# A change to a kernel

A Trainium2 kernel in Tile for eight cores. Each change is traced through the code before it is run; then its result is given, and at the end why.

## The inputs

From the reference program:

~~~python
D_MODEL = 1024
BATCH = 1
SEQ = 512
DEPTH = 2
SB_HEADS = 8
SB_HEAD_DIM = 64
SB_WIDTH = SB_HEADS * SB_HEAD_DIM
DIFF_HEADS = 4
DIFF_QK_DIM = 64
DIFF_V_DIM = 2 * DIFF_QK_DIM
DIFF_QK_WIDTH = DIFF_HEADS * 2 * DIFF_QK_DIM
DIFF_V_WIDTH = DIFF_HEADS * DIFF_V_DIM
ROPE_THETA = 500000.0
ROT_DIM = DIFF_QK_DIM // 4
Q_BLOCK = 128
IN_COLS = 3 * SB_WIDTH + 2 * DIFF_QK_WIDTH + DIFF_V_WIDTH + 2 * D_MODEL
PEER_HEADS = 8
PEER_N_KEYS = 128
PEER_N_EXPERTS = PEER_N_KEYS * PEER_N_KEYS
PEER_TOPK = 16
PEER_QUERY_DIM = 256
PEER_HALF_DIM = PEER_QUERY_DIM // 2
PEER_CHUNK = 128
NORM_EPS = 1e-6
kernel_name = "hybrid_sb_diffattn_peer_adaln"
_drawn_inputs = setup_float32
def setup_float32(seed: int = 0) -> dict:
    key = jax.random.key(0)
    ks = jax.random.split(key, 20)
    f32 = jnp.float32
    D = D_MODEL
    nrm = lambda k, shape, s: jax.random.normal(k, shape, f32) * s
    return {
        "x": nrm(ks[0], (BATCH, SEQ, D), 1.0),
        "c": nrm(ks[1], (BATCH, D), 1.0),
        "norm1_g": 1.0 + nrm(ks[2], (DEPTH, D), 0.02),
        "norm2_g": 1.0 + nrm(ks[3], (DEPTH, D), 0.02),
        "ada_w": nrm(ks[4], (DEPTH, D, 6 * D), 0.5 * D ** -0.5),
        "ada_b": nrm(ks[5], (DEPTH, 6 * D), 0.02),
        "w_in": nrm(ks[6], (DEPTH, D, IN_COLS), D ** -0.5),
        "gate_b": nrm(ks[7], (DEPTH, 2 * D), 0.02),
        "diff_lambda": nrm(ks[8], (DEPTH, 4, DIFF_QK_DIM), 0.1),
        "diff_subln_g": 1.0 + nrm(ks[9], (DEPTH, DIFF_V_DIM), 0.02),
        "w_branch_sb": nrm(ks[10], (DEPTH, SB_WIDTH, D), SB_WIDTH ** -0.5),
        "w_branch_diff": nrm(ks[11], (DEPTH, DIFF_V_WIDTH, D), DIFF_V_WIDTH ** -0.5),
        "w_out": nrm(ks[12], (DEPTH, D, D), D ** -0.5),
        "peer_wq": nrm(ks[13], (DEPTH, D, PEER_HEADS * PEER_QUERY_DIM), D ** -0.5),
        "peer_subkeys": nrm(ks[14], (DEPTH, PEER_HEADS, 2, PEER_N_KEYS, PEER_HALF_DIM), PEER_HALF_DIM ** -0.5),
        "peer_u": nrm(ks[15], (DEPTH, PEER_N_EXPERTS, D), D ** -0.5),
        "peer_v": nrm(ks[16], (DEPTH, PEER_N_EXPERTS, D), 1.0),
        "final_g": 1.0 + nrm(ks[17], (D,), 0.02),
    }
def setup_float32(seed=0):
    import zlib
    import numpy as np
    out = dict(_drawn_inputs(seed))
    spreads = {}
    factors = {'gate_b': 4.031, 'diff_subln_g': 3.279, 'final_g': 2.872}
    for name, (base, spread) in spreads.items():
        noise = np.random.default_rng([zlib.crc32(name.encode()), seed]).standard_normal(out[name].shape)
        drawn = base * np.exp(spread * noise) if base else spread * noise
        out[name] = __import__('jax').numpy.asarray(drawn.astype(out[name].dtype))
    for name, factor in factors.items():
        out[name] = (out[name] * factor).astype(out[name].dtype)
    return out
def setup_inputs():
    return {k: jnp.asarray(v).astype(jnp.bfloat16) for k, v in setup_float32(0).items()}
~~~

## The kernel

This version passes the check below. Parts that the changes do not touch are left out, as marked.

~~~python
import math
import numpy as np
import ml_dtypes
import concourse.bass as bass
from concourse import mybir
from concourse.kernels.custom_comms.mesh import tile_mesh_allgather_device, tile_mesh_alltoall_device
F32 = mybir.dt.float32
BF = mybir.dt.bfloat16
FH = mybir.dt.float16
I32 = mybir.dt.int32
ACT = mybir.ActivationFunctionType
ALU = mybir.AluOpType
AX = mybir.AxisListType
GROUPS = [list(range(8))]
EIGHT = ("core_a", "core_b", "hbm")
EPS = 1e-6
NEG = -1e30
def input_shard_spec():
    return {
        "x": (None, EIGHT, None),
        "c": (None, EIGHT),
        "ada_w": (None, EIGHT, None),
        "peer_wq": (None, None, EIGHT),
        "peer_subkeys": (None, EIGHT, None, None, None),
        "peer_u": (None, EIGHT, None),
        "peer_v": (None, EIGHT, None),
    }
# ... lines 28 to 43 left out
    sel = np.zeros((2, 128, 64))
# ... lines 45 to 60 left out
    code = [16 * a + b for a, b in pairs]
    assert len(code) == 54
    ii = np.broadcast_to(np.concatenate([np.arange(128), np.array(code), np.zeros(10)]).astype(np.int32)[None, :],
                         (128, 192)).copy()
    iox = np.broadcast_to(np.repeat(np.arange(128), 16)[None, :], (128, 2048)).astype(np.float16).copy()
    return cb, sel.astype(bf), cs, ii, iox
def kernel(tc, ins, outs):
# ... lines 68 to 70 left out
    sel_d = nc.inline_tensor(sel_np, name="c_sel")
    cs_d = nc.inline_tensor(cs_np, name="c_cs")
    ii_d = nc.inline_tensor(ii_np, name="c_ii")
    iox_d = nc.inline_tensor(iox_np, name="c_iox")
    pid = nc.sync.partition_id()
# ... lines 76 to 81 left out
    ):
        def ps(name, shape=(128, 512), dtype=F32, tag="ps"):
            return pp.tile(list(shape), dtype, name=name, tag=tag, bufs={"ps": 4, "pa": 2, "pg": 2}[tag])
        def after(later, earlier):
            tc.add_manual_dep(later.ins, earlier.ins.name,
                              mybir.DependencyInfo(mybir.DependencyClass.Sync, mybir.DependencyReason.DATA),
                              reason="bulk load behind exchange")
        def order(later, earlier):
            if earlier is not None:
                tc.add_manual_dep(later.ins, earlier.ins.name,
                                  mybir.DependencyInfo(mybir.DependencyClass.NoSync, mybir.DependencyReason.DATA),
                                  reason="program order")
        turn = [0]
        def stream():
            turn[0] += 1
            return f"s{turn[0] % 3}"
        def allgather(out, in_):
            tile_mesh_allgather_device(tc, out, in_, "R p f -> S p R f", replica_groups=GROUPS, stream=stream())
        def alltoall(out, in_):
            tile_mesh_alltoall_device(tc, out, in_, replica_groups=GROUPS, stream=stream())
        hist, flight = [], []
        def bulk(out, in_, gate=None, window=2.5):
            d = nc.sync.dma_start(out=out, in_=in_)
            if gate is not None:
                after(d, gate)
            if hist:
                order(d, hist[-1])
            hist.append(d)
            flight.append(2.0 * math.prod(out.shape) / 3.3e5 * (2 if out.shape[-1] < 256 else 1))
            ahead, j = 0.0, len(hist) - 2
            while j >= 0 and ahead + flight[j] < window:
                ahead += flight[j]
                j -= 1
            if j >= 0:
                after(d, hist[j])
            return d
        mms = []
        def pe(r):
            if mms:
                order(r, mms[-1])
            mms.append(r)
            return r
        def mm(*a, **k):
            return pe(nc.tensor.matmul(*a, **k))
        def transpose(*a):
            return pe(nc.tensor.transpose(*a))
        awA = ap.tile([128, 2048], BF, name="awA", tag="c0")
        nc.scalar.dma_start(out=awA[:], in_=ins["ada_w"][0, :, 0:2048])
        nc.scalar.preload_act_table_set("natural_log_exp_and_others")
        ccol = cp.tile([128, 1], BF, name="ccol")
        nc.sync.dma_start(out=ccol[:], in_=ins["c"][:, :].rearrange("o p -> p o"))
        cb = cp.tile([128, 10, 128], BF, name="cb")
        rows = cp.tile([32, 128], BF, name="rows")
        rows1 = cp.tile([16, 128], BF, name="rows1")
        xrow = tp.tile([64, 1024], BF, name="xrow", tag="f2k", bufs=4)
        nc.sync.dma_start(out=xrow[:], in_=ins["x"][0, :, :])
        nc.sync.dma_start(out=cb[:, 0:2, :], in_=cb_d[:, 0:256].rearrange("p (a b) -> p a b", a=2))
        arow = tp.tile([96, 128], BF, name="arow", bufs=1)
# ... lines 140 to 143 left out
        def add_rows(key, ap_):
            nonlocal off
            n = ap_.shape[0]
            bulk(rows[off:off + n, :], ap_)
            prow[key] = 16 + off
            off += n
        ident, ones, nones, negtri, keep_sb, mask_sb, mask_df, iota, swap, ones128 = (cb[:, k, :] for k in range(10))
        epsc = cp.tile([128, 1], F32, name="epsc")
        nc.vector.memset(epsc[:], EPS)
        onec = cp.tile([128, 1], F32, name="onec")
        nc.vector.memset(onec[:], 1.0)
        cact = cp.tile([128, 1], FH, name="cact")
        ce = tp.tile([128, 1], F32, name="ce")
# ... lines 157 to 162 left out
        sixty = cp.tile([128, 1], F32, name="sixty")
        nc.vector.memset(sixty[:], 60.0)
        cols = cp.tile([128, 64], F32, name="cols")
        def col(key, k=0, n=1):
            o = prow[key] + k
            return cols[:, o:o + n]
        modv = [cp.tile([128, 48], F32, name=f"modv{l}") for l in range(2)]
        adab = cp.tile([128, 96], F32, name="adab")
        gsh = {}
        mloc_op = []
        def ada_mm(l, t0, chunks):
            ps_m = ps("ps_m")
            t = 0
            for aw in chunks:
                for j in range(aw.shape[1] // 128):
                    mm(ps_m[:, t:t + 1], aw[:, j * 128:(j + 1) * 128], cact[:], start=True, stop=True)
                    t += 1
            mloc = cp.tile([128, t], F32, name=f"mloc{l}{t0}")
            mloc_op.append(nc.vector.tensor_copy(mloc[:], ps_m[:, 0:t]))
            mg = tp.tile([128, 8, t], F32, name="mpart", tag="f2k", bufs=4)
            allgather(mg[:], mloc[:])
            return l, t0, t, mg
        def ada_sum(l, t0, t, mg, behind=None):
            parts = [(l, t0, 0, t)] if t <= 48 else [(l, t0, 0, 48), (0, 40, 48, t)]
            for l_, t0, a, b in parts:
                n_ = t0 + b - a
                o = modv[l_][:, t0:n_]
                order(nc.vector.tensor_reduce(o, mg[:, :, a:b].rearrange("p r t -> p t r"), AX.X, ALU.add), behind)
                nc.vector.tensor_tensor(o, o, adab[:, 48 * l_ + t0:48 * l_ + n_], ALU.add)
        def mod(l, which):
            return modv[l][:, which * 8:(which + 1) * 8]
        def mod_gs(l, n):
            g_ = cp.tile([128, 8], F32, name=f"gs{l}{n}")
            r_ = nc.vector.scalar_tensor_tensor(g_[:], mod(l, 1 + 3 * n), 1.0, col(f"n{n + 1}", 8 * l, 8), ALU.add, ALU.mult)
            gsh[l, n] = g_[:], mod(l, 3 * n)
            return r_
# ... lines 199 to 202 left out
        xT = cp.tile([128, 8, 64], F32, name="xT", tag="xres", bufs=3)
        sqx = tp.tile([128, 8, 64], BF, name="sqx", tag="f1k", bufs=2)
# ... lines 205 to 211 left out
        def row_consts():
            ps_q = ps("ps_rowb", (128, 8, 128), BF)
            transpose(ps_q[:, 0, 0:off], rows[0:off, :], ident[0:off, 0:off])
            nc.scalar.activation(cols[:, 16:16 + off], ps_q[:, 0, 0:off], ACT.Copy)
        gbrow = tp.tile([4, 128], BF, name="gbrow", bufs=1)
        gbc = cp.tile([128, 4], F32, name="gbc")
        def load_gb(gate):
            for l in range(2):
                bulk(gbrow[2 * l:2 * l + 2, :], ins["gate_b"][l, :].rearrange("(b c) -> b c", b=2)[:, bass.ds(pid * 128, 128)], gate)
        def gb_consts():
            pgb = ps("ps_gb", (128, 8, 128), BF)
            transpose(pgb[:, 0, 0:4], gbrow[:], ident[0:4, 0:4])
            nc.vector.tensor_scalar(gbc[:], pgb[:, 0, 0:4], 60.0, None, ALU.add)
        identh = cp.tile([128, 128], FH, name="identh")
        W = {}
        def load_w1(l, gate=None, part=8):
            w1 = wp.tile([128, 8, 704], BF, name="w1")
            wi = ins["w_in"][l, :, :]
            pieces = [(pid * 64 + 1536, 128, 64), (pid * 64 + 2048, 192, 64), (pid * 64, 0, 64), (pid * 64 + 512, 64, 64),
                      (pid * 64 + 1024, 512, 64), ((pid // 2) * 128 + 2560, 576, 128),
                      (pid * 128 + 3072, 256, 128), (pid * 128 + 4096, 384, 128)]
            for j, (so, do, n) in enumerate(pieces):
                if j == part:
                    W["w1g", l] = (w1, wi, pieces[4:])
                    break
                bulk(w1[:, :, do:do + n], wi[:, bass.ds(so, n)].rearrange("(k p) c -> p k c", p=128), gate)
            W["w1", l] = w1
        def load_q(l, gate=None):
            wq = wp.tile([128, 8, 256], BF, name="wq")
            skr = tp.tile([128, 2, 128], BF, name="skr")
            for a in range(2):
                bulk(wq[:, 4 * a:4 * a + 4, :], ins["peer_wq"][l, 512 * a:512 * a + 512, :].rearrange("(k p) c -> p k c", p=128), gate)
            bulk(skr[:], ins["peer_subkeys"][l, 0, :, :, :].rearrange("c n d -> n c d"), gate)
            W["wq", l] = wq
            W["skr", l] = skr
        def load_post(l, gate):
            wbs = wp.tile([64, 8, 1024], BF, name="wbs", tag="wA")
            wbd = wp.tile([128, 4, 1024], BF, name="wbd", tag="c0")
            wo = wp.tile([128, 8, 1024], BF, name="wo", tag="wB")
            if l == 0:
                W["lp"] = tp.tile([128, 2, 4, 64], BF, name="lp", tag="f1k", bufs=2)
                bulk(W["lp"][:], ins["diff_lambda"][:, :, :].flatten().unsqueeze(0).broadcast_to([128, 512])
                     .rearrange("p (l a d) -> p l a d", l=2, a=4), gate, 4.0)
            for a in range(2):
                bulk(wbs[:, 4 * a:4 * a + 4, :], ins["w_branch_sb"][l, 256 * a:256 * a + 256, :]
                     .rearrange("(h p) c -> p h c", p=64), gate, 4.0)
            for a in range(2):
                bulk(wbd[:, 2 * a:2 * a + 2, :], ins["w_branch_diff"][l, 256 * a:256 * a + 256, :]
                     .rearrange("(h p) c -> p h c", p=128), gate, 4.0)
            if l == 0:
                W["awB"] = awB = ap.tile([128, 3072], BF, name="awB", tag="c1")
                for a in range(3):
                    bulk(awB[:, 1024 * a:1024 * a + 1024], ins["ada_w"][0, :, 2048 + 1024 * a:3072 + 1024 * a], window=4.0)
            W["post", l] = wbs, wbd, wo
            load_wo(l, range(2))
            if l == 1:
                load_wo(1, range(2, 4))
        def load_wo(l, pieces, gate=None):
            for a in pieces:
                bulk(W["post", l][2][:, 2 * a:2 * a + 2, :], ins["w_out"][l, 256 * a:256 * a + 256, :]
                     .rearrange("(h p) c -> p h c", p=128), gate)
        def load_v(l, gate):
            vs = [wp.tile([128, 8, 1024], BF, name="vA", tag="wA"), wp.tile([128, 8, 1024], BF, name="vB", tag="wB")]
            for a in range(8):
                bulk(vs[a // 4][:, 2 * (a % 4):2 * (a % 4) + 2, :],
                     ins["peer_v"][l, 256 * a:256 * a + 256, :].rearrange("(i p) d -> p i d", p=128), gate)
            W["v", l] = vs
        def load_u(l, idx, gate=None):
            for i in idx:
                us = wp.tile([128, 1024], BF, name=f"u{i}")
                bulk(us[:], ins["peer_u"][l, i * 128:(i + 1) * 128, :], gate)
                W.setdefault(("u", l), []).append(us)
        def u_tr(l, idx, engs="avavvavav", behind=None, tags=("pa", "pg", "pa", "ps", "ps", "ps", "pg", "pa", "pg")):
            for n_, i in enumerate(idx):
                us = W["u", l][i]
                pu = ps("ps_u", (128, 8, 128), BF, tag=tags[n_ % len(tags)])
                for k in range(8):
                    transpose(pu[:, k, :], us[:, k * 128:(k + 1) * 128], ident)
                if engs[n_ % len(engs)] == "a":
                    nc.scalar.activation(us[:], pu[:].rearrange("p k e -> p (k e)"), ACT.Copy)
                else:
                    order(nc.vector.tensor_copy(us[:], pu[:].rearrange("p k e -> p (k e)")), behind)
        def u_pre(l, i):
            us = W["u", l][i]
            pu = ps("ps_u", (128, 8, 128), BF, tag="pg")
            for k in range(8):
                transpose(pu[:, k, :], us[:, k * 128:(k + 1) * 128], ident)
            return lambda behind: order(nc.scalar.activation(us[:], pu[:].rearrange("p k e -> p (k e)"), ACT.Copy), behind)
        cs = cp.tile([128, 2, 512], FH, name="cs")
        bulk(cb[:, 2:10, :], cb_d[:, 256:1280].rearrange("p (a b) -> p a b", a=8))
        bulk(cs[:], cs_d[:, :].rearrange("p (a b) -> p a b", a=2))
        load_w1(0, mloc_op[0], 4)
        nlam = cp.tile([128, 2], F32, name="nlam")
        subg = cp.tile([128, 2], F32, name="subg")
        ii = cp.tile([128, 192], I32, name="ii")
        sel = cp.tile([128, 64], BF, name="sel")
        iox = cp.tile([128, 128, 16], FH, name="iox")
        def late_consts():
            bulk(ii[:], ii_d[:, :])
            bulk(sel[:], sel_d[bass.ds(pid % 2, 1), :, :].rearrange("o p t -> (o p) t"))
        def lam_consts(lp):
            lpp = tp.tile([128, 2, 2, 64], F32, name="lpp", tag="f2k", bufs=4)
            lps = cp.tile([128, 2, 2], F32, name="lps")
            for l in range(2):
                nc.vector.tensor_tensor(lpp[:, l], lp[:, l, 0::2, :], lp[:, l, 1::2, :], ALU.mult)
            nc.vector.tensor_reduce(lps[:], lpp[:], AX.X, ALU.add)
            nc.scalar.activation(lps[:], lps[:], ACT.Exp)
            for l in range(2):
                li = 0.8 - 0.6 * math.exp(-0.3 * l)
                nc.vector.scalar_tensor_tensor(nlam[:, l:l + 1], lps[:, l, 1:2], -li, lps[:, l, 0:1], ALU.add, ALU.subtract)
                nc.vector.tensor_scalar(subg[:, l:l + 1], col("sub", l), 1.0 - li, None, ALU.mult)
        def rms_scale(src, out):
            nc.scalar.activation(out, src, ACT.Ln, bias=epsc[:])
            return nc.scalar.activation(out, out, ACT.Exp, scale=-0.5)
        def new_H(name):
            return ap.tile([128, 2, 8, 8, 32], FH, name=f"H{name}", tag="H")
        def send_H(H, h, hb):
            allgather(H[:, h].rearrange("p r k t -> p r (k t)"), hb[:].rearrange("p k t -> p (k t)"))
        def finish_norm(l, n, h, xg, rs, H, behind=None):
            hb = tp.tile([128, 8, 32], FH, name="hb", bufs=2)
            order(nc.vector.tensor_tensor(xg, xg, rs.unsqueeze(1).broadcast_to([128, 8, 32]), ALU.mult), behind)
            r_ = nc.vector.tensor_tensor(hb[:], xg, gsh[l, n][1].unsqueeze(2).broadcast_to([128, 8, 32]), ALU.add)
            send_H(H, h, hb)
            return r_
# ... lines 336 to 340 left out
        rs = tp.tile([128, 64], F32, name="rs1", bufs=1)
# ... lines 342 to 345 left out
        xn = tp.tile([128, 8, 64], F32, name="xnf", tag="f2k", bufs=4)
        hb_op = None
        for h in range(2):
            hs = slice(32 * h, 32 * h + 32)
            r_ = (nc.gpsimd if h else nc.vector).tensor_tensor(xn[:, :, hs], xT[:, :, hs], rs[:, hs].unsqueeze(1).broadcast_to([128, 8, 32]), ALU.mult)
            if h == 0:
                order(r_, gs_op)
            hb = tp.tile([128, 8, 32], FH, name="hb", bufs=2)
            order(nc.vector.tensor_tensor(xn[:, :, hs], xn[:, :, hs], gs.unsqueeze(2).broadcast_to([128, 8, 32]), ALU.mult), hb_op)
            hb_op = nc.vector.tensor_tensor(hb[:], xn[:, :, hs], sh.unsqueeze(2).broadcast_to([128, 8, 32]), ALU.add)
            send_H(H1, h, hb)
        order(nc.vector.tensor_copy(identh[:], ident), hb_op)
        w1_, wi_, pieces_ = W["w1g", 0]
        for so, do, n in pieces_[0:2]:
            bulk(w1_[:, :, do:do + n], wi_[:, bass.ds(so, n)].rearrange("(k p) c -> p k c", p=128), hb_op)
        add_rows("n2", ins["norm2_g"][:, :].rearrange("l (k p) -> (l k) p", p=128))
        add_rows("fg", ins["final_g"][:].rearrange("(k p) -> k p", p=128))
        add_rows("sub", ins["diff_subln_g"][:, :])
        def warm_up(n):
            warm = ps("ps_warm")
            for k in range(n):
                mm(warm[:, 0:256], ident, cb[:, 0:2, :].rearrange("p a b -> p (a b)"), start=True, stop=True)
        def halves(p_, w_, c0, H):
            out_ = []
            for h in range(2):
                for k in range(8):
                    out_.append(mm(p_[:].rearrange("p (r h t) -> p h r t", r=8, h=2)[:, h], w_[:, k, c0:c0 + 128],
                                   H[:, h, :, k, :], start=(k == 0), stop=(k == 7)))
            return out_
        warm_up(24)
        for l in range(2):
            w1 = W["w1", l]
            def proj(name, c0, ks=range(8), p_=None, tag="ps"):
                p_ = p_ or ps(name, tag=tag)
                for k in ks:
                    mm(p_[:].rearrange("p (r h t) -> p h r t", r=8, h=2), w1[:, k, c0:c0 + 128],
                       H1[:, :, :, k, :], start=(k == 0), stop=(k == 7))
                return p_
            arena = ap.tile([128, 8192], FH, name="arena", tag="bigA")
            Hall = ap.tile([128, 4, 8, 2, 2, 32], FH, name="Hall", tag="b0")
            arena2 = ap.tile([128, 2048], FH, name="arena2", tag="b1")
# ... lines 387 to 390 left out
            def at(p, n):
                nonlocal aoff
                v_ = arena[0:p, aoff:aoff + n]
                aoff += n
                return v_
            pqk = ps("ps_dqk")
            first = halves(pqk, w1, 128, H1)
            qkb = tp.tile([128, 512], FH, name="qkb", tag="f1k", bufs=2)
            nc.scalar.activation(qkb[:], pqk[:], ACT.Copy)
            pqk = proj("ps_sqk", 0)
            sq_ = at(64, 512)
            sk_ = at(64, 512)
            sb_op = None
            for hs in (slice(256, 512), slice(0, 256)):
                sb_op = nc.vector.tensor_scalar(sq_[:, hs], pqk[0:64, hs], 0.125, None, ALU.mult)
                nc.scalar.activation(sk_[:, hs], pqk[64:128, hs], ACT.Copy)
            for m in range(4):
                for r in range(2):
                    nc.gpsimd.tensor_copy(
                        Hall[:, m, :, r, :, :].rearrange("p k h t -> p h k t"), H1[:, :, 2 * m + r, :, :])
            if l == 0:
                for so, do, n in pieces_[2:]:
                    bulk(w1_[:, :, do:do + n], wi_[:, bass.ds(so, n)].rearrange("(k p) c -> p k c", p=128), first[0])
                load_gb(first[0])
            load_post(l, first[0])
            psw = ps("ps_sw")
            mm(psw[:], swap, qkb[:], start=True, stop=True)
            t1 = tp.tile([128, 512], F32, name="t1", tag="f2k", bufs=4)
            t2 = tp.tile([128, 512], F32, name="t2", tag="f2k", bufs=4)
# ... lines 420 to 426 left out
            def vproj(m):
                p_ = ps("ps_v")
                for k in range(8):
                    mm(p_[:, 0:192], Hall[:, m, k].rearrange("p r h t -> p (r h t)"), w1[:, k, 512:704],
                       start=(k == 0), stop=(k == 7))
                nc.vector.tensor_copy(vv[:, m, :], p_[:, 0:192])
            vproj(0)
            sps = [None] * 4
            for grp in ((3, 2), (1,), (0,)):
# ... lines 436 to 441 left out
                ab = tp.tile([128, 512], F32, name="ab", tag="f2k", bufs=4)
                if grp == (0,):
                    nc.vector.tensor_scalar(ab[:, 0:o_], z[:, 0:o_], 60.0, None, ALU.min)
                else:
                    nc.scalar.activation(ab[:, 0:o_], z[:, 0:o_], ACT.Abs)
                nc.scalar.activation(ab[:, 0:o_], ab[:, 0:o_], ACT.Exp, scale=1.0 if grp == (0,) else -1.0)
                nc.scalar.activation(ab[:, 0:o_], ab[:, 0:o_], ACT.Ln, bias=onec[:])
                spg = at(128, o_)
                if grp == (0,):
                    nc.vector.tensor_tensor(spg, z[:, 0:o_], ab[:, 0:o_], ALU.max)
                else:
                    nc.vector.scalar_tensor_tensor(spg, z[:, 0:o_], 0.0, ab[:, 0:o_], ALU.max, ALU.add)
                o_ = 0
# ... lines 455 to 462 left out
            for qt in range(4):
                n = 128 * (qt + 1)
                s_ = ps("ps_s", tag="ps" if qt >= 2 else "pa")
                mm(s_[:, 0:n], dq[:, qt * 128:n], dk[:, 0:n], start=True, stop=False)
                mm(s_[:, qt * 128:n], ident, mask_df, start=False, stop=True)
                mx = tp.tile([128, 4], F32, name="mx", bufs=4)
                nc.vector.tensor_reduce(mx[:, 0:1], s_[:, 0:n], AX.X, ALU.min)
                p_ = at(128, n) if qt < 3 else tp.tile([128, 512], FH, name="pexp", bufs=1)
# ... lines 471 to 474 left out
                if qt == 1:
# ... lines 476 to 479 left out
                    def gate_pre(b, p_, behind=None):
                        ge = tp.tile([128, 512], F32, name="ge", tag="f2k", bufs=4)
                        r_ = nc.scalar.activation(ge[:], p_[:], ACT.Relu, bias=gbc[:, 2 * l + b:2 * l + b + 1])
                        order(r_, behind)
                        ges.append(ge)
                        return r_
                    grecv = ap.tile([128, 2, 8, 64], FH, name="grecv")
                    def gate_act(b, behind):
                        ge = ges[b]
                        order(nc.scalar.activation(ge[:], ge[:], ACT.Exp, scale=-1.0, bias=sixty[:]), behind)
                        nc.scalar.activation(ge[:], ge[:], ACT.Ln, bias=onec[:])
                    def gate_fin(b, behind=None):
                        order(nc.scalar.activation(gsend[:, b], ges[b][:].rearrange("p (r t) -> p r t", r=8), ACT.Exp, scale=-1.0), behind)
                    def gate_send(b):
                        alltoall(grecv[:, b], gsend[:, b])
# ... lines 495 to 499 left out
            def sbw(grp):
                a = ps("ps_a")
                o_ = 0
                for k in grp:
                    n = 512 - 128 * k
                    a_ = a[:, o_:o_ + n]
                    o_ += n
                    mm(a_, sk_[:, k * 128:(k + 1) * 128], sq_[:, k * 128:512], start=(k == grp[0]), stop=False)
                    mm(a_, negtri, sps[k], start=False, stop=False)
                    for k2 in range(k + 1, 4):
# ... lines 510 to 520 left out
            def ptr(qt):
                pt_ = ps("ps_pt", (128, 8, 128), FH, tag="pg")
                for k in range(qt + 1):
                    transpose(pt_[:, k, :], pes[qt][:, k * 128:(k + 1) * 128], identh[:])
                nc.vector.tensor_copy(pT[:, 0:qt + 1, qt * 128:qt * 128 + 128], pt_[:, 0:qt + 1, :])
# ... lines 526 to 536 left out
            ysb = ps("ps_ysb")
            yd = ps("ps_yd")
            for k in range(4):
                mm(yd[:, k * 128:512], vv[:, k, 64:192], pT[:, k, k * 128:512], start=(k == 0), stop=(k == 3))
            for k in range(4):
                mm(ysb[0:64, k * 128:512], vv[:, k, 0:64], wws[k], start=(k == 0), stop=(k == 3))
            gate_act(0, pe_op)
            gate_fin(0)
            nc.vector.tensor_copy(ysd, yd[:].rearrange("p (r t) -> p r t", r=8))
            yss_op = nc.scalar.activation(yss[0:64], ysb[0:64, :].rearrange("p (r t) -> p r t", r=8), ACT.Copy)
            if l == 0:
                load_wo(0, range(2, 4), yss_op)
                late_consts()
                load_q(0)
                load_u(0, range(9))
            yrd = ap.tile([128, 8, 64], FH, name="yrd")
            alltoall(yrd[:], ysd)
            yrs = ap.tile([64, 8, 64], FH, name="yrs")
            alltoall(yrs[:], yss[0:64])
            gate_send(0)
            gate_pre(1, proj("ps_g", 384, range(4, 8), pg1))
            gate_act(1, yss_op)
            if l == 0:
                adaB = ada_mm(0, 16, [W["awB"][:]])
            wbs, wbd, wo = W["post", l]
            ydc = tp.tile([128, 4, 64], F32, name="ydc", tag="f1k", bufs=2)
            nc.vector.scalar_tensor_tensor(ydc[:], yrd[:, 1::2, :], nlam[:, l:l + 1], yrd[:, 0::2, :], ALU.mult, ALU.add)
            ysq = tp.tile([128, 4, 64], BF, name="ysq", bufs=1)
            ydq_op = nc.vector.tensor_tensor(ysq[:], ydc[:], ydc[:], ALU.mult)
            psa = ps("ps_ba", (128, 8, 64))
            def sb_branch(ms):
                for m in ms:
                    for r in range(8):
                        mm(psa[:, m, :], wbs[:, r, m * 128:(m + 1) * 128], yrs[:, r, :], start=(r == 0), stop=(r == 7))
# ... lines 571 to 575 left out
            rsd = tp.tile([128, 256], F32, name="rsd", tag="f2k", bufs=4)
            if l == 0:
                gate_fin(1)
                rms_scale(pn[:, 0:256], rsd[:])
            else:
                gate_fin(1, rms_scale(pn[:, 0:256], rsd[:]))
            gate_send(1)
            ydn = tp.tile([128, 4, 64], FH, name="ydn", bufs=1)
            ydn_op = nc.vector.scalar_tensor_tensor(ydn[:].rearrange("p a b -> p (a b)"), ydc[:].rearrange("p a b -> p (a b)"),
                                                    subg[:, l:l + 1], rsd[:], ALU.mult, ALU.mult)
            mga = tp.tile([128, 8, 64], FH, name="mga", tag="f2k", bufs=4)
            mgb = tp.tile([128, 8, 64], FH, name="mgb", tag="f2k", bufs=4)
            mg = tp.tile([128, 8, 64], FH, name="mg", tag="f1k", bufs=2)
# ... lines 589 to 600 left out
            if l == 0:
                ada_sum(*adaB, behind=mg_op)
                mod_gs(0, 1)
            x1 = cp.tile([128, 8, 64], F32, name=f"x1_{l}", tag="xres", bufs=3)
            H2 = new_H(f"b{l}")
            sq = tp.tile([128, 8, 64], BF, name="sq1", tag="f1k", bufs=2)
            xg = tp.tile([128, 8, 64], F32, name="xg1", tag="f2k", bufs=4)
            skr = W["skr", l]
            warm_up(4)
            for m0, nm in ((0, 4), (4, 3), (7, 1)):
                psy = ps("ps_y", (128, 4, 64))
                for m in range(nm):
                    for k in range(8):
                        mm(psy[:, m, :], wo[:, k, (m0 + m) * 128:(m0 + m + 1) * 128], mg[:, k, :],
                           start=(k == 0), stop=(k == 7))
                xs = x1[:, m0:m0 + nm, :]
                for m in range(nm):
                    nc.vector.scalar_tensor_tensor(xs[:, m], psy[:, m], mod(l, 2)[:, m0 + m:m0 + m + 1],
                                                   xcur[:, m0 + m, :], ALU.mult, ALU.add)
                if nm == 1:
                    nc.vector.tensor_tensor(sq[:, m0:m0 + nm], xs, xs, ALU.mult)
                else:
                    nc.scalar.activation(sq[:, m0:m0 + nm], xs, ACT.Square)
                nc.gpsimd.tensor_tensor(xg[:, m0:m0 + nm], xs, gsh[l, 1][0][:, m0:m0 + nm].unsqueeze(2).broadcast_to([128, nm, 64]), ALU.mult)
            u_evac = u_pre(l, 9 * l)
            ps_sk = ps("ps_sk", (128, 2, 512), BF)
            for c in range(2):
                transpose(ps_sk[:, c, 0:128], skr[:, c, :], ident)
            skT = wp.tile([128, 2, 128], BF, name="skT")
            nc.scalar.activation(skT[:], ps_sk[:, :, 0:128], ACT.Copy)
            pn = ps("ps_n")
            for k in range(8):
                mm(pn[:, 0:64], ones, sq[:, k, :], start=(k == 0), stop=(k == 7))
            rs = tp.tile([128, 64], F32, name="rs1", bufs=1)
            u_evac(rms_scale(pn[:, 0:64], rs[:]))
            hb_op = None
            for h in range(2):
                hs = slice(32 * h, 32 * h + 32)
                hb_op = finish_norm(l, 1, h, xg[:, :, hs], rs[:, hs], H2, hb_op)
            if l == 0:
                u_tr(0, range(1, 9), behind=hb_op)
            else:
                u_tr(1, range(10, 16), behind=hb_op)
                warm_up(2)
            wq = W["wq", l]
            qfirst = []
            S_itx = ap.tile([128, 2, 1024], I32, name="S", tag="c1")
            S = S_itx[:, 0].rearrange("p (m c n) -> p m c n", m=4, c=2)
            itx = S_itx[:, 1].bitcast(FH).rearrange("p (c m a b) -> p c m a b", c=2, m=4, a=16)
            qTs = []
            for c in range(2):
                pq = ps("ps_q")
                if c == 0:
                    qfirst = halves(pq, wq, 0, H2)
                else:
                    for k in range(8):
                        mm(pq[:].rearrange("p (r h t) -> p h r t", r=8, h=2), wq[:, k, 128:256],
                           H2[:, :, :, k, :], start=(k == 0), stop=(k == 7))
                qT = tp.tile([128, 512], FH, name="qT", tag="f2k", bufs=4)
                nc.scalar.activation(qT[:], pq[:], ACT.Copy)
                qTs.append(qT)
            def scores(c):
                pS = ps("ps_S", (128, 4, 128))
                for m in range(4):
                    mm(pS[:, m, :], qTs[c][:, m * 128:(m + 1) * 128], skT[:, c, :], start=True, stop=True)
                nc.vector.scalar_tensor_tensor(S[:, :, c, :], pS[:].bitcast(I32), -128,
                                               ii[:, 0:128].unsqueeze(1).broadcast_to([128, 4, 128]),
                                               ALU.bitwise_and, ALU.bitwise_or)
            actT = ap.tile([128, 2, 16, 256], FH, name="actT", tag="bigA")
            glast = [None]
            def gemm1(i, hook=None):
                pa = ps("ps_a1", tag=("pa", "ps", "ps")[i % 3])
                for k in range(8):
                    mm(pa[:].rearrange("p (h r t) -> p h r t", h=2, r=8), W["u", l][i][:, k * 128:(k + 1) * 128],
                       H2[:, :, :, k, :], start=(k == 0), stop=(k == 7))
                    if k == 2 and hook:
                        hook()
                glast[0] = nc.scalar.activation(actT[:, :, i, :], pa[:].rearrange("p (h n) -> p h n", h=2), ACT.Gelu)
            scores(0)
            gemm1(0, lambda: scores(1))
            if l == 0:
                load_u(0, range(9, 16), qfirst[0])
                bulk(iox[:], iox_d[:, :].rearrange("p (a b) -> p a b", a=128), qfirst[0])
                aw1 = []
                for a in range(2):
                    t_ = ap.tile([128, 3072 + 1024 * a], BF, name=f"awC{a}", tag=f"b{a}")
                    for b in range(2):
                        bulk(t_[:, 1536 * b:1536 * b + 1536], ins["ada_w"][1, :, 3072 * a + 1536 * b:3072 * a + 1536 * b + 1536], qfirst[0])
                    aw1.append(t_)
                bulk(t_[:, 3072:4096], ins["ada_w"][0, :, 5120:6144], qfirst[0])
            load_v(l, qfirst[0])
            vs = W["v", l]
            T = tp.tile([128, 4, 2, 16], F32, name="T", bufs=1)
            for m in range(4):
                for c in range(2):
                    sv = S[:, m, c, :].bitcast(F32)
                    nc.vector.max(T[:, m, c, 0:8], sv)
                    s2 = tp.tile([128, 128], F32, name="s2")
                    nc.vector.match_replace(s2[:], T[:, m, c, 0:8], sv, -3e38)
                    nc.vector.max(T[:, m, c, 8:16], s2[:])
            itop = tp.tile([128, 4, 2, 16], I32, name="itop", bufs=1)
# ... lines 702 to 704 left out
            cand = tp.tile([128, 4, 54], F32, name="cand", bufs=1)
# ... lines 706 to 711 left out
            nc.vector.scalar_tensor_tensor(cand[:].bitcast(I32), cand[:].bitcast(I32), -256,
                                           ii[:, 128:182].unsqueeze(1).broadcast_to([128, 4, 54]),
                                           ALU.bitwise_and, ALU.bitwise_or)
            B = tp.tile([128, 4, 16], F32, name="B", bufs=1)
            for m in range(4):
                nc.vector.max(B[:, m, 0:8], cand[:, m, :])
                c2 = tp.tile([128, 54], F32, name="c2")
                nc.vector.match_replace(c2[:], B[:, m, 0:8], cand[:, m, :], -3e38)
                nc.vector.max(B[:, m, 8:16], c2[:])
            ge_ = tp.tile([128, 4, 16], F32, name="ge_", bufs=1)
            gsm = tp.tile([128, 4], F32, name="gsm", bufs=1)
# ... lines 723 to 726 left out
            rsnd = tp.tile([128, 4, 2, 3, 16], FH, name="rsnd", bufs=1)
            res = tp.tile([128, 3, 4, 16], FH, name="res", bufs=1)
            nc.vector.tensor_tensor(res[:, 0], ge_[:], gsm[:].unsqueeze(2).broadcast_to([128, 4, 16]), ALU.mult)
            kk = tp.tile([128, 2, 4, 16], I32, name="kk", bufs=1)
            nc.vector.tensor_scalar(kk[:, 0], B[:].bitcast(I32), 255, 4, ALU.bitwise_and, ALU.logical_shift_right)
            nc.vector.tensor_scalar(kk[:, 1], B[:].bitcast(I32), 15, None, ALU.bitwise_and)
            kf = tp.tile([128, 2, 4, 16], FH, name="kf", bufs=1)
            nc.vector.tensor_copy(kf[:], kk[:])
            eq = ap.tile([128, 8, 16, 16], FH, name="eq", tag="c0")
# ... lines 736 to 743 left out
            rrec = tp.tile([128, 8, 3, 16], FH, name="rrec", bufs=1)
            alltoall(rrec[:].rearrange("p r a b -> p r (a b)"),
                                      rsnd[:].rearrange("p m d a b -> p (m d) (a b)"))
            ent = tp.tile([128, 3, 64], FH, name="ent", bufs=1)
            def entries():
                pe_ = ps("ps_e", (128, 8, 64))
                rc2 = tp.tile([128, 3, 128], FH, name="rc2", bufs=1)
                nc.vector.tensor_copy(rc2[:].rearrange("p a (r b) -> p a r b", r=8), rrec[:].rearrange("p r a b -> p a r b"))
                for a in range(3):
                    mm(pe_[:, a, :], rc2[:, a, :], sel[:], start=True, stop=True)
                nc.vector.tensor_copy(ent[:], pe_[:, 0:3, :])
            G = [None, None]
            GR = [None, None]
            AB = {}
            def onehots(tc_):
                A_ = tp.tile([128, 128, 16], FH, name="Aoh", tag="f4k", bufs=4)
                B_ = tp.tile([128, 128, 16], FH, name="Boh", tag="f4k", bufs=4)
                e_ = [ent[:, a, 16 * tc_:16 * tc_ + 16].unsqueeze(1).broadcast_to([128, 128, 16]) for a in range(3)]
                nc.vector.tensor_tensor(B_[:], iox[:], e_[2], ALU.is_equal)
                nc.vector.tensor_tensor(A_[:], iox[:], e_[1], ALU.is_equal)
                nc.vector.tensor_tensor(A_[:], A_[:], e_[0], ALU.mult)
                AB[tc_] = A_, B_
            def gates(tc_, t4s):
                A_, B_ = AB[tc_]
                hf = tc_ // 2
                if G[hf] is None:
                    G[hf] = ap.tile([128, 128, 32], FH, name=f"G{hf}", tag=f"b{hf}")
                    GR[hf] = ap.tile([128, 8, 16, 32], FH, name=f"GR{hf}", tag=f"c{hf}")
                for t4 in t4s:
                    pg = ps("ps_G", (128, 4, 128), tag="pa" if tc_ == 3 and t4 == 0 else "pg")
                    for tt in range(4):
                        mm(pg[:, tt, :], B_[:, :, 4 * t4 + tt], A_[:, :, 4 * t4 + tt], start=True, stop=True)
                    t0 = 16 * (tc_ % 2) + 4 * t4
                    nc.scalar.activation(G[hf][:, :, t0:t0 + 4].rearrange("p i t -> p t i"), pg[:], ACT.Copy)
                if tc_ % 2 == 1 and t4s[-1] == 3:
                    alltoall(GR[hf][:].rearrange("p r i t -> p r (i t)"),
                                              G[hf][:].rearrange("p (r i) t -> p r (i t)", r=8))
            ent_mm = []
            def do_entries():
                entries()
                if l == 0:
                    load_w1(1, mms[-1])
                    load_q(1, mms[-1])
                for t_ in range(4):
                    onehots(t_)
            plan = {7: do_entries, 10: lambda: gates(0, (0, 1)), 11: lambda: gates(0, (2, 3)), 12: lambda: gates(1, (0, 1)),
                    13: lambda: gates(1, (2, 3)), 14: lambda: gates(2, (0, 1)), 15: lambda: gates(2, (2, 3))}
            for i in range(1, 16):
                gemm1(i)
                if l == 0 and 2 <= i <= 8:
                    u_tr(0, [i + 7], "a", tags=("pg",))
                if l == 0 and i == 4:
                    adaC = ada_mm(1, 0, [t_[:] for t_ in aw1])
                if i in plan:
                    plan[i]()
            order(nc.scalar.preload_act_table_set("natural_log_exp_and_others"), glast[0])
            x2 = cp.tile([128, 8, 64], F32, name=f"x2_{l}", tag="xres", bufs=3)
            if l == 0:
                ada_sum(*adaC)
                for n in range(2):
                    mod_gs(1, n)
            def mult(hf):
                r_ = None
                for g in range(4):
                    av = actT[:, hf, 4 * g:4 * g + 4, :].rearrange("p i (r t) -> p i r t", r=8)
                    r_ = nc.vector.tensor_tensor(av, av, GR[hf][:, :, 4 * g:4 * g + 4, :].rearrange("p r i t -> p i r t"), ALU.mult)
                return r_
            parts = ((0, 32), (32, 32)) if l == 0 else ((0, 32), (32, 16), (48, 16))
            osend, orecv, pz = {}, {}, {}
            def xslice(tiles, p, c0, nd):
                t0, n = parts[p]
                b_ = 64 * (t0 % 32) + 8 * n * c0
                return tiles[t0 // 32][:, b_:b_ + 8 * n * nd]
            def gemm2(p, d, c0, nd):
                t0, n = parts[p]
                hf = t0 // 32
                if hf not in osend:
                    osend[hf] = ap.tile([128, 2048], BF, name=f"os{hf}", tag=f"b{hf}")
                    orecv[hf] = ap.tile([128, 2048], BF, name=f"or{hf}", tag=f"c{hf}")
                po_ = ps("ps_o")
                for i in range(16):
# ... lines 825 to 827 left out
                    mm(po_[:, 0:8 * n], vs[i // 8][:, i % 8, d * 128:(d + 1) * 128], av, start=(i == 0), stop=(i == 15))
                dv = xslice(osend, p, c0, nd).rearrange("p (r d t) -> p r d t", r=8, d=nd)[:, :, d - c0, :]
                src = po_[:, 0:8 * n].rearrange("p (r t) -> p r t", r=8)
                if p == 0 and d % 2 == 1:
                    order(nc.vector.tensor_copy(dv, src), mult1 if d == 7 else None)
                else:
                    nc.scalar.activation(dv, src, ACT.Copy)
            def send(p, c0, nd):
                alltoall(*(xslice(t_, p, c0, nd).rearrange("p (r c) -> p r c", r=8) for t_ in (orecv, osend)))
            tot = [None]
            squares = {}
            def total(p, c0, nd):
                t0, n = parts[p]
                rv = xslice(orecv, p, c0, nd).rearrange("p (r c) -> p r c", r=8)
                hs = slice(t0, t0 + n)
                xs = x2[:, c0:c0 + nd, hs]
                if nd >= 4:
                    order(nc.vector.tensor_reduce(xs, rv.rearrange("p r (d t) -> p d t r", d=nd), AX.X, ALU.add), tot[0])
                    nc.vector.tensor_tensor(xs, xs, mod(l, 5)[:, c0:c0 + nd].unsqueeze(2).broadcast_to([128, nd, n]), ALU.mult)
                    tot[0] = nc.vector.tensor_tensor(xs, xs, x1[:, c0:c0 + nd, hs], ALU.add)
                else:
                    if p not in pz:
                        pz[p] = ps("ps_sum", (128, 8, n), tag="pa")
                    src = pz[p][:, c0:c0 + nd, :]
                    for r in range(8):
                        mm(src, ident, rv[:, r, :], start=(r == 0), stop=(r == 7))
                    for j in range(nd):
                        order(nc.vector.scalar_tensor_tensor(xs[:, j], src[:, j], mod(l, 5)[:, c0 + j:c0 + j + 1],
                                                             x1[:, c0 + j, hs], ALU.mult, ALU.add), tot[0])
                if p not in nrm:
                    nrm[p] = (tp.tile([128, 8, 32], BF, name="sq", bufs=2) if l == 0 else
                              sq4[:, 32 * t0:32 * (t0 + n)].rearrange("p (k q t) -> p k q t", k=8, q=4),
                              tp.tile([128, 8, 32], F32, name="xg", bufs=2))
                sq_, xg_ = nrm[p]
                g_ = (col("fg", 0, 8) if l == 1 else gsh[1, 0][0])[:, c0:c0 + nd].unsqueeze(2).broadcast_to([128, nd, n])
                if l == 0:
                    tot[0] = nc.vector.tensor_tensor(sq_[:, c0:c0 + nd], xs, xs, ALU.mult)
                    nc.gpsimd.tensor_tensor(xg_[:, c0:c0 + nd], xs, g_, ALU.mult)
                else:
                    xb = xs.unsqueeze(2).broadcast_to([128, nd, 4, n])
                    if nd >= 4:
                        squares[p] = lambda: nc.scalar.activation(sq_[:, c0:c0 + nd], xb, ACT.Square)
                    else:
                        tot[0] = nc.vector.tensor_tensor(sq_[:, c0:c0 + nd], xb, xb, ALU.mult)
                    nc.gpsimd.tensor_tensor(xgt(xg_, n).rearrange("p j q t -> p q j t")[:, c0 // 2:(c0 + nd) // 2],
                                            xs.rearrange("p (q j) t -> p q j t", j=2), g_.rearrange("p (q j) t -> p q j t", j=2), ALU.mult)
            def xgt(xg_, n):
                return xg_[:].rearrange("p a b -> p (a b)")[:, 0:8 * n].rearrange("p (j q t) -> p j q t", j=2, q=4)
            nrm = {}
            if l == 1:
                tailb = wp.tile([128, 2560], BF, name="tailb", tag="w1")
                identf = tailb[:, 0:256].bitcast(F32)
                sq4 = tailb[:, 512:2560]
                nc.vector.tensor_copy(identf, ident)
            def half_rstd(hf):
                pn = ps("ps_n")
                for k in range(8):
                    mm(pn[:, 0:32], ones, nrm[hf][0][:, k, :], start=(k == 0), stop=(k == 7))
                rst = tp.tile([128, 32], F32, name="rs")
                rms_scale(pn[:, 0:32], rst[:])
                return rst[:]
            def next_half(hf):
                return finish_norm(1, 0, hf, nrm[hf][1][:], half_rstd(hf), Hn)
            def final_out(p):
# ... lines 892 to 897 left out
                for j in range(2):
                    transpose(pf[0:m_, j, :], xgt(nrm[p][1], n)[:, j].rearrange("p q t -> p (q t)"), identf)
                rst = tp.tile([128, 1], F32, name="rsf")
                nc.scalar.activation(rst[0:m_], pn[0:m_, 0:1], ACT.Ln, bias=epsc[0:m_])
                nc.scalar.activation(rst[0:m_], rst[0:m_], ACT.Exp, scale=-0.5)
                fo = tp.tile([128, 256], BF, name="fo", tag="hb", bufs=2)
                nc.vector.tensor_scalar(fo[0:m_], pf[0:m_].rearrange("p j d -> p (j d)"), rst[0:m_], None, ALU.mult)
                fall = ap.tile([128, 8, 256], BF, name=f"fall{p}", tag=("H", "c0", "b0")[p])
                ov = outs[0][0, :, :].rearrange("(r t) d -> t r d", r=8)[t0:t0 + n]
                pieces = 2 if p == 2 else 1
                for a in range(pieces):
                    w_ = m_ // pieces
                    allgather(fall[w_ * a:w_ * a + w_], fo[w_ * a:w_ * a + w_])
                for q in range(4):
                    (nc.sync, nc.scalar)[q % 2].dma_start(out=ov[:, :, 256 * q:256 * q + 256], in_=fall[n * q:n * q + n])
            mult1 = None
            mlast = mult(0)
            if l == 0:
                load_u(1, range(16), mlast)
            Hn = None
            for d in range(8):
                if d == 6:
                    mult1 = mult(1)
                if d < 2:
                    gates(3, ((0, 1), (2, 3))[d])
                gemm2(0, d, 0, 8)
            send(0, 0, 8)
            if l == 0:
                for d in range(8):
                    gemm2(1, d, *((0, 4) if d < 4 else (4, 2) if d < 6 else (6, 2)))
                    if d == 2:
                        total(0, 0, 8)
# ... lines 930 to 939 left out
                total(1, 4, 2)
                u_tr(1, range(0, 2), "a", tags=("pg", "ps"))
                total(1, 6, 2)
                hb_op = next_half(1)
                u_tr(1, range(2, 9), "av", behind=hb_op, tags=("pg", "ps"))
                H1 = Hn
            else:
                for d in range(8):
                    gemm2(1, d, 0, 8)
# ... lines 949 to 951 left out
                for d in range(8):
                    gemm2(2, d, *((0, 4) if d < 4 else (4, 2) if d < 6 else (6, 2)))
                    if d == 3:
                        send(2, 0, 4)
                        squares[0]()
                    if d == 5:
                        send(2, 4, 2)
# ... lines 959 to 962 left out
                total(2, 0, 4)
                squares[1]()
                squares[2]()
                total(2, 4, 2)
                final_out(1)
# ... lines 968 to 971 left out
~~~

## The check

Each version is built for the chip and then run in the instruction-level simulator with its race detector on. The run must end, and the outputs must be finite and agree with the reference within bounds. A version can fail by a data race, a semaphore race, a deadlock, NaN or inf, wrong values, a read of memory that it has not written, or a refusal by the build. The simulator fills memory that was never written with NaN and refuses most reads of bytes that still belong to an earlier tile. Tile gives a tile its slot at its first write; tiles of one tag take their slots in the order in which the code first writes them, while other ready work may be reordered; a deadlock over slots is found when the kernel is built.

## Change 1, to the kernel above

~~~diff
--- before.py
+++ after.py
@@ -306,9 +306,9 @@
         ii = cp.tile([128, 192], I32, name="ii")
         sel = cp.tile([128, 64], BF, name="sel")
         iox = cp.tile([128, 128, 16], FH, name="iox")
-        def late_consts():
-            bulk(ii[:], ii_d[:, :])
-            bulk(sel[:], sel_d[bass.ds(pid % 2, 1), :, :].rearrange("o p t -> (o p) t"))
+        def late_consts(gate):
+            bulk(ii[:], ii_d[:, :], gate)
+            bulk(sel[:], sel_d[bass.ds(pid % 2, 1), :, :].rearrange("o p t -> (o p) t"), gate)
         def lam_consts(lp):
             lpp = tp.tile([128, 2, 2, 64], F32, name="lpp", tag="f2k", bufs=4)
             lps = cp.tile([128, 2, 2], F32, name="lps")
@@ -546,9 +546,8 @@
             yss_op = nc.scalar.activation(yss[0:64], ysb[0:64, :].rearrange("p (r t) -> p r t", r=8), ACT.Copy)
             if l == 0:
                 load_wo(0, range(2, 4), yss_op)
-                late_consts()
                 load_q(0)
-                load_u(0, range(9))
+                load_u(0, range(8))
             yrd = ap.tile([128, 8, 64], FH, name="yrd")
             alltoall(yrd[:], ysd)
             yrs = ap.tile([64, 8, 64], FH, name="yrs")
@@ -638,7 +637,7 @@
                 hs = slice(32 * h, 32 * h + 32)
                 hb_op = finish_norm(l, 1, h, xg[:, :, hs], rs[:, hs], H2, hb_op)
             if l == 0:
-                u_tr(0, range(1, 9), behind=hb_op)
+                u_tr(0, range(1, 8), behind=hb_op)
             else:
                 u_tr(1, range(10, 16), behind=hb_op)
                 warm_up(2)
@@ -676,10 +675,12 @@
                     if k == 2 and hook:
                         hook()
                 glast[0] = nc.scalar.activation(actT[:, :, i, :], pa[:].rearrange("p (h n) -> p h n", h=2), ACT.Gelu)
+            if l == 0:
+                late_consts(qfirst[0])
             scores(0)
             gemm1(0, lambda: scores(1))
             if l == 0:
-                load_u(0, range(9, 16), qfirst[0])
+                load_u(0, range(8, 16), qfirst[0])
                 bulk(iox[:], iox_d[:, :].rearrange("p (a b) -> p a b", a=128), qfirst[0])
                 aw1 = []
                 for a in range(2):
@@ -790,7 +791,7 @@
                     13: lambda: gates(1, (2, 3)), 14: lambda: gates(2, (0, 1)), 15: lambda: gates(2, (2, 3))}
             for i in range(1, 16):
                 gemm1(i)
-                if l == 0 and 2 <= i <= 8:
+                if l == 0 and 1 <= i <= 8:
                     u_tr(0, [i + 7], "a", tags=("pg",))
                 if l == 0 and i == 4:
                     adaC = ada_mm(1, 0, [t_[:] for t_ in aw1])
@@ -865,12 +866,17 @@
                     nc.gpsimd.tensor_tensor(xg_[:, c0:c0 + nd], xs, g_, ALU.mult)
                 else:
                     xb = xs.unsqueeze(2).broadcast_to([128, nd, 4, n])
+                    def gain():
+                        nc.gpsimd.tensor_tensor(xgt(xg_, n).rearrange("p j q t -> p q j t")[:, c0 // 2:(c0 + nd) // 2],
+                                                xs.rearrange("p (q j) t -> p q j t", j=2), g_.rearrange("p (q j) t -> p q j t", j=2), ALU.mult)
                     if nd >= 4:
-                        squares[p] = lambda: nc.scalar.activation(sq_[:, c0:c0 + nd], xb, ACT.Square)
+                        def late():
+                            nc.scalar.activation(sq_[:, c0:c0 + nd], xb, ACT.Square)
+                            gain()
+                        squares[p] = late
                     else:
                         tot[0] = nc.vector.tensor_tensor(sq_[:, c0:c0 + nd], xb, xb, ALU.mult)
-                    nc.gpsimd.tensor_tensor(xgt(xg_, n).rearrange("p j q t -> p q j t")[:, c0 // 2:(c0 + nd) // 2],
-                                            xs.rearrange("p (q j) t -> p q j t", j=2), g_.rearrange("p (q j) t -> p q j t", j=2), ALU.mult)
+                        gain()
             def xgt(xg_, n):
                 return xg_[:].rearrange("p a b -> p (a b)")[:, 0:8 * n].rearrange("p (j q t) -> p j q t", j=2, q=4)
             nrm = {}
@@ -909,7 +915,7 @@
                     w_ = m_ // pieces
                     allgather(fall[w_ * a:w_ * a + w_], fo[w_ * a:w_ * a + w_])
                 for q in range(4):
-                    (nc.sync, nc.scalar)[q % 2].dma_start(out=ov[:, :, 256 * q:256 * q + 256], in_=fall[n * q:n * q + n])
+                    (nc.sync, nc.scalar if p == 2 else nc.sync)[q % 2].dma_start(out=ov[:, :, 256 * q:256 * q + 256], in_=fall[n * q:n * q + n])
             mult1 = None
             mlast = mult(0)
             if l == 0:
~~~

### Trace

1. Hunks in order.
 - Hunk 1: `late_consts` takes a `gate` and hands it to two `bulk` loads, writing `ii` [128,192] I32 and `sel` [128,64] BF (pool `cp`, each with its own tag).
 - Hunk 2: after `load_wo(0, range(2, 4), yss_op)` the `late_consts()` call goes, and `load_u(0, range(9))` becomes `range(8)`.
 - Hunk 3: `u_tr(0, range(1, 9))` becomes `range(1, 8)`; this touches PSUM tags pa/pg/ps and tiles u1..u7.
 - Hunk 4: `late_consts(qfirst[0])` is issued just before `scores(0)`, and the second u load becomes `range(8, 16)`.
 - Hunk 5: the in-loop transpose guard becomes `1 <= i <= 8`, so `[i + 7]` covers 8..15, with PSUM tag pg.
 - Hunk 6: in `total`, layer 1, the GpSimd multiply becomes `gain()`. For `nd >= 4` it is deferred into `squares[p]`. It touches the `xg` tiles (bufs=2), `x2` and `cols`.
 - Hunk 7: output DMAs of parts 0 and 1 all go on `nc.sync`; part 2 keeps sync/scalar.

2. Is `ii` or `sel` read before its new load? The first printed reader of `ii` is in `scores`: `ii[:, 0:128].unsqueeze(1)...`. In code, `late_consts(qfirst[0])` precedes `scores(0)`, and `scores(1)` is reached only through the hook of `gemm1(0)`. The second reader is `ii[:, 128:182]` in the `cand` step, later still. `sel[:]` is read in `entries()`, run from `plan[7]`. Both tiles are therefore written earlier in code than every printed read, and the tracked read-after-write puts a wait on each reader. In layer 1 nothing reloads them, and both tiles live in `cp` with unique tags, so the bytes persist. The lines partly left out inside `late_consts`' neighbourhood (157 to 162, 205 to 211) stand before `ii` is created; lines 336 to 345 set up the first norm and are not shown.

3. Is the gate defined, and of the right kind? `qfirst = halves(pq, wq, 0, H2)` runs in the c == 0 trip, before the definition of `gemm1`. `halves` appends the return of `mm`, which is `pe(r)`, returning `r`. `after(d, gate)` uses `.ins` and `.ins.name`, as `load_u(0, range(9, 16), qfirst[0])` already did. The dependency runs from an earlier PE instruction to a later DMA.

4. Can the new gate close a cycle? Chain for layer 0:
 - `ii` DMA waits for `qfirst[0]`, the first matmul on `wq` and `H2`. That matmul needs the `wq` load, issued by `load_q(0)` much earlier in `hist`.
 - `bulk` orders each DMA only behind earlier ones: `order(d, hist[-1])` and `after(d, hist[j])` with j below the current index.
 - DVE in `scores(0)` needs `ii`; PE reaches `gemm1(0)` and the `scores(1)` matmuls, which need `qTs`, `skT` and a free "ps" slot. The slots are freed by ACT and DVE work that does not depend on any later PE instruction.
 - The loads u8..u15, `iox`, the ada pieces and `load_v` follow in the sync order. `ii` has its slot free from the start, so it cannot block them for ever.
 The graph points backwards in code throughout; no cycle.

5. Do the u indices still meet their tiles? `load_u` appends to `W["u", 0]`: idx 0..7 gives positions 0..7, then 8..15 gives positions 8..15. `u_pre(0, 0)` does u0; `u_tr(0, range(1, 8))` does u1..u7; the loop at i=1 does u8, at i=4 u11, at i=8 u15. Every tile is transposed once. Readers: `gemm1(1)` reads u1, transposed already; `gemm1(8)` reads u8, transposed in trip 1; `gemm1(15)` reads u15, transposed in trip 8. Had trip 1 been missed, u8 would stay untransposed; `1 <= i` covers it. Layer 1 uses `range(0, 2)`, `range(2, 9)`, `u_pre(1, 9)` and `range(10, 16)`, untouched, with `load_u(1, range(16), mlast)` in one go.

6. PSUM for the added transpose at i=1. Tag "pg" has 2 slots. Its previous users are `u_pre` (pg), then `u_tr` n_=1 and n_=6 (pg in the tags tuple). n_=1 and n_=6 are evacuated by "v" in `"avavvavav"`, behind `hb_op`, an earlier DVE instruction. The third allocation after these waits for copies whose inputs are earlier PE transposes. The dropped n_=7 use was a "pa" slot. At i=1, PE waits for the u8 load, which depends on `qfirst[0]` and earlier bulks only. The evacuation is `nc.scalar.activation` from PSUM to SBUF, BF to BF: legal. No bank is shared between live tiles.

7. Is u8 overwritten while still read? `us` is written in place after its eight transposes read it; `pu` depends on all eight, and the write depends on `pu`. Same shape as the other trips; `nc.scalar` copies after the PE completes through a tracked dependency.

8. Closures in hunk 6. `late` and `gain` capture `xs`, `xg_`, `g_`, `n`, `c0`, `nd`, `sq_`, `xb`. All are locals of one call of `total`, so each call has its own cells; `total` does not rebind them afterwards. `xgt` is a later `def` in the same layer body and is bound before any `total` runs. With `nd >= 4` each part stores once (parts 0 and 1 with nd=8 in the unprinted lines or equivalent, part 2 with `total(2, 0, 4)`), so no stored closure is overwritten before its call on the printed lines.

9. Is each deferred gain issued before `final_out` reads `xg`? `final_out` transposes `xgt(nrm[p][1], n)`. Its `pn` lines are left out, but `pn[0:m_, 0:1]` with `sq4` as the only store of squares implies that the Square must already be issued before it, and `gain()` is issued in the same call. For p=1 the print shows `squares[1]()` before `final_out(1)`. For p=2, `squares[2]()` gives c0=0..3 and the direct `gain()` in `total(2, 4, 2)` and its successor give the remaining columns. For p=0, `squares[0]()` stands at d == 3; `final_out(0)` is in left-out code, and no guess is made beyond the square argument.

10. Slots of `xg`, bufs=2, three parts in layer 1. First writes used to come in `total`; now they come at `squares[0]`, `squares[1]`, `squares[2]`. Code order stays 0, 1, 2. Part 2's write needs part 0's slot, released after part 0's transposes. Could the new order put part 2's first write by the direct `gain()` ahead of part 1's? `squares[1]()` and `squares[2]()` both precede `total(2, 4, 2)`, so no. Layer 0's two tiles are released by `next_half`. The demand for part 0's slot only moves later than before, from `total(2, 0, 4)` to `squares[2]()`.

11. Values and hazards of the later multiply. `xs` is a slice of `x2`; part 2's writes go to columns 48..63, disjoint from 0..31 and 32..47. `g_` is `col("fg")`, constant. GpSimd reads SBUF only, all F32: legal. `sq4` and `xg` do not overlap: one is in `tailb`, the other in `tp`.

12. Output DMAs. `(nc.sync, nc.scalar if p == 2 else nc.sync)[q % 2]` parses as a two-element tuple; q%2 picks sync for both when p < 2. Destinations for q are disjoint column blocks of 256, and the source partitions `n * q:n * q + n` are disjoint. The Trainium skill's DMA engines page says that DMAs of one queue are not ordered in completion, and none of these depends on another. Reuse of the `fall` bytes is not at issue, as each part has its own tag.

13. Weighing. Nothing found is a failure. The riskiest new access is the deferred GpSimd write of `xg`, closed by `squares[1]()` before `final_out(1)`, with part 0 relying on left-out placement. Next is the gated `ii` load, closed by `late_consts(qfirst[0])` ahead of `scores(0)`. The forecast is a pass.

Verdict before the run: it passes the check (chance of passing: 88 in 100).

### Result

The version passed the check.

## Why change 1 passed

A near version read memory that it had not written, or went out of bounds:

~~~text
concourse.bass_interp.WorkerFailure: Worker process crashed during simulation: 1 (exit code 1), 2 (exit code 1), 3 (exit code 1), 4 (exit code 1), 5 (exit code 1), 6 (exit code 1), 7 (exit code 1), 8 (exit code 1)
Worker 1 raised RuntimeError: Attempt to read data for sbuf tensor ii_200 (id: 33) accessed memory that's uninitialized
(The other workers' errors are in this exception's `raised`, and on stderr.)
~~~

From that version to this one:

~~~diff
--- before.py
+++ after.py
@@ -676,8 +676,9 @@
                         hook()
                 glast[0] = nc.scalar.activation(actT[:, :, i, :], pa[:].rearrange("p (h n) -> p h n", h=2), ACT.Gelu)
+            if l == 0:
+                late_consts(qfirst[0])
             scores(0)
             gemm1(0, lambda: scores(1))
             if l == 0:
-                late_consts(qfirst[0])
                 load_u(0, range(8, 16), qfirst[0])
                 bulk(iox[:], iox_d[:, :].rearrange("p (a b) -> p a b", a=128), qfirst[0])
~~~

The change moves the first load of `ii` from the attention part of layer 0 to just before the key scores. The place to break is the order in code against the first reader: `scores` reads `ii[:, 0:128].unsqueeze(1)` in its `scalar_tensor_tensor`. Tile derives a wait from the accesses traced so far, so a read traced before the write gets no wait on it.

Here `late_consts(qfirst[0])` stands above `scores(0)`, and `scores(1)` comes later through the hook of `gemm1(0)`. `cand` and `entries()`, which read `ii` and `sel`, come later still. Each read therefore follows its load.

In the near version the call stood below `gemm1(0, lambda: scores(1))`, after both score reads. Its run ended with "Attempt to read data for sbuf tensor ii_200 (id: 33) accessed memory that's uninitialized". The differing lines move only that call, and the reader is likely the operand in `scores(0)`, since the message names the tensor but no instruction.

The gate adds no cycle: `qfirst[0]` is an earlier matmul on `wq` and `H2`, neither of which needs `ii`. The rule comes from the code and the message, with Tile's tracking of dependencies by access history.

The trace in hindsight. The forecast was right. Step 2 decided it by placing the load before `scores(0)`, and step 4 showed that the gate points backwards.

Step 6 is right: in `"avavvavav"` index 1 and index 6 are both v, so n_=1 and n_=6 are evacuated on the vector engine. Its "The dropped n_=7 use was a "pa" slot" is correct. Step 2 says that lines 336 to 345 are not shown, but one of them, the `rs` tile, is printed; nothing turns on it.

Step 9 rested on left-out lines for `squares[0]()` against `final_out(0)`, and step 8 guessed at the unprinted `total` calls; the pass settles both for this build in the simulator. On a chip: not run.

To carry over. When the load of a constant tile is moved later, find its first reader in traced order, calls through hooks included, and check that the load is still traced before it.
